# A change to a kernel

A Trainium2 kernel in Tile for eight cores. Each change is traced through the code before it is run; then its result is given, and at the end why.

## The inputs

From the reference program:

~~~python
D_MODEL = 2048
BATCH = 1
SEQ = 256
DEPTH = 1
EPS = 1e-6
D_MIX = D_MODEL
D_CONV = D_MIX // 4
CONV_WIDTH = 31
D_GLA = D_MIX // 2
GLA_HEADS = 4
GLA_DK = D_GLA // 2 // GLA_HEADS
GLA_DV = D_GLA // GLA_HEADS
GLA_KEY = GLA_HEADS * GLA_DK
GLA_RANK = 16
GLA_GATE_NORMALIZER = 16.0
GLA_CHUNK = 64
D_FOX = D_MIX - D_CONV - D_GLA
FOX_HEADS = 4
FOX_DH = D_FOX // FOX_HEADS
FOX_BLOCK = 128
IN_SPLITS = (D_CONV, D_CONV, GLA_KEY, GLA_KEY, D_GLA, D_GLA, GLA_RANK, D_FOX, D_FOX, D_FOX, FOX_HEADS)
D_IN = 2 * D_CONV + 2 * GLA_KEY + 2 * D_GLA + GLA_RANK + 3 * D_FOX + FOX_HEADS
N_GROUPS = 4
EXPERTS_PER_GROUP = 8
D_EXPERT = D_MODEL // 4
TOP_K_INNER = 2
kernel_name = 'hymba_style_conv_gla_fox_hmoe'
_drawn_inputs = setup_float32
def setup_float32(seed: int = 0) -> dict:
    key = jax.random.key(0)
    ks = jax.random.split(key, 24)
    f32 = jnp.float32
    nrm = lambda k, shape, s: jax.random.normal(k, shape, f32) * s
    L = DEPTH
    return {
        'x': nrm(ks[0], (BATCH, SEQ, D_MODEL), 1.0),
        'norm1_g': 1.0 + nrm(ks[1], (L, D_MODEL), 0.02),
        'w_in': nrm(ks[2], (L, D_MODEL, D_IN), D_MODEL ** -0.5),
        'conv_w': nrm(ks[3], (L, CONV_WIDTH, D_CONV), CONV_WIDTH ** -0.5),
        'conv_b': nrm(ks[4], (L, D_CONV), 0.01),
        'conv_ln_g': 1.0 + nrm(ks[5], (L, D_CONV), 0.02),
        'conv_ln_b': nrm(ks[6], (L, D_CONV), 0.01),
        'gla_w2': nrm(ks[7], (L, GLA_RANK, GLA_KEY), GLA_RANK ** -0.5),
        'gla_b2': nrm(ks[8], (L, GLA_KEY), 0.01),
        'gla_norm_g': 1.0 + nrm(ks[9], (L, GLA_DV), 0.02),
        'fox_f_b': 2.0 + nrm(ks[10], (L, FOX_HEADS), 0.5),
        'w_out': nrm(ks[11], (L, D_MIX, D_MODEL), D_MIX ** -0.5),
        'norm2_g': 1.0 + nrm(ks[12], (L, D_MODEL), 0.02),
        'router_group_w': nrm(ks[13], (L, D_MODEL, N_GROUPS), D_MODEL ** -0.5),
        'router_group_b': nrm(ks[14], (L, N_GROUPS), 0.01),
        'router_expert_w': nrm(ks[15], (L, N_GROUPS, D_MODEL, EXPERTS_PER_GROUP), D_MODEL ** -0.5),
        'router_expert_b': nrm(ks[16], (L, N_GROUPS, EXPERTS_PER_GROUP), 0.01),
        'ffn_w_gate': nrm(ks[17], (L, N_GROUPS, EXPERTS_PER_GROUP, D_MODEL, D_EXPERT), D_MODEL ** -0.5),
        'ffn_w_up': nrm(ks[18], (L, N_GROUPS, EXPERTS_PER_GROUP, D_MODEL, D_EXPERT), D_MODEL ** -0.5),
        'ffn_w_down': nrm(ks[19], (L, N_GROUPS, EXPERTS_PER_GROUP, D_EXPERT, D_MODEL), D_EXPERT ** -0.5),
        'final_norm_g': 1.0 + nrm(ks[20], (D_MODEL,), 0.02),
    }
def setup_float32(seed=0):
    import zlib
    import numpy as np
    out = dict(_drawn_inputs(seed))
    spreads = {}
    factors = {'conv_b': 5.547,
     'conv_ln_g': 17.144,
     'conv_ln_b': 34.989,
     'gla_b2': 24.744,
     'gla_norm_g': 13.041,
     'router_group_b': 14.442,
     'router_expert_b': 14.041,
     'final_norm_g': 8.21,
     'fox_f_b': 3.196,
     'norm2_g': 4.461}
    for name, (base, spread) in spreads.items():
        noise = np.random.default_rng([zlib.crc32(name.encode()), seed]).standard_normal(out[name].shape)
        drawn = base * np.exp(spread * noise) if base else spread * noise
        out[name] = __import__('jax').numpy.asarray(drawn.astype(out[name].dtype))
    for name, factor in factors.items():
        out[name] = (out[name] * factor).astype(out[name].dtype)
    return out
def setup_inputs():
    return {k: jnp.asarray(v).astype(jnp.bfloat16) for k, v in setup_float32(0).items()}
~~~

## The kernel

This version passes the check below. Parts that the changes do not touch are left out, as marked.

~~~python
from contextlib import ExitStack
from concourse import mybir
import concourse.bass as bass
from concourse.replica_groups import get_cc_xor_peer_info
F32 = mybir.dt.float32
F16 = mybir.dt.float16
BF = mybir.dt.bfloat16
I32 = mybir.dt.int32
ALU = mybir.AluOpType
ACTF = mybir.ActivationFunctionType
AX = mybir.AxisListType
ET = mybir.EngineType
EPS = 1e-6
GROUPS = [list(range(8))]
ALL8 = ("core_a", "core_b", "hbm")
BIG = 1e30
CAP = 64
NW, NL = 6, 3
OUTSTANDING = 4
def input_shard_spec():
    ex = (None, ("core_a", "core_b"), "hbm", None, None)
    return {"w_out": (None, ALL8, None), "ffn_w_gate": ex, "ffn_w_up": ex, "ffn_w_down": ex}
def kernel(tc, ins, outs):
    nc = tc.nc
    V, A, G, PE, SP = nc.vector, nc.scalar, nc.gpsimd, nc.tensor, nc.sync
    out = outs[0]
    pid = nc.partition_id()
    role = (pid // 2 + 1) // 2
    def ts2(eng, o, i, s1, s2, op0, op1):
        return eng.tensor_scalar(out=o, in0=i, scalar1=s1, scalar2=s2, op0=op0, op1=op1)
    with ExitStack() as st, nc.allow_low_precision(reason="0/1 sums and fp16 values"):
        cst = st.enter_context(tc.sbuf_pool(name="cst", bufs=1))
# ... lines 33 to 35 left out
        def bank(dt=F32):
            return psp.tile([128, 512 if dt == F32 else 1024], dt, name="bk", tag="bk")
        compute = {e: role for e in (ET.PE, ET.Activation, ET.DVE, ET.Pool)}
        tc.switch_hint(compute, 3, "role")
        mhalf = cst.tile([128, 2], F32, name="mhalf")
        G.memset(mhalf[:], -0.5)
        def dep(a, b, cls):
            a, b = (getattr(x, "ins", x) for x in (a, b))
            tc.add_manual_dep(a, b.name, mybir.DependencyInfo(cls, mybir.DependencyReason.DATA), reason="order")
        def order_after(a, b):
            dep(a, b, mybir.DependencyClass.NoSync)
        def rsq(o):
            return G.tensor_tensor(out=o, in0=o, in1=mhalf[0:o.shape[0], 0:o.shape[1]], op=ALU.pow)
        early = tc.sbuf_pool(name="early", bufs=1)
        ep = early.__enter__()
        xt = ep.tile([128, 2, 2048], BF, name="xt")
        for i in range(2):
            (A if i else SP).dma_start(out=xt[:, i, :], in_=ins["x"][0, i * 128:(i + 1) * 128, :])
        pa = cst.tile([20, 128], BF, name="pa")
        SP.dma_start(out=pa[0:16, :], in_=ins["norm1_g"][0].rearrange("(k p) -> k p", p=128))
        cwa = ep.tile([31, 512], BF, name="cwa")
        w2a = ep.tile([16, 512], BF, name="w2a")
        pb = cst.tile([26, 128], BF, name="pb")
        cvb = cst.tile([1, 512], BF, name="cvb")
        fb = cst.tile([1, 4], BF, name="fb")
        def row_params(names, r0):
            for name, n in names:
                SP.dma_start(out=pb[r0:r0 + n, :], in_=ins[name][0].rearrange("(k p) -> k p", p=128))
                r0 += n
        w0 = ep.tile([128, 16, 256], BF, name="w0")
        w1 = ep.tile([128, 16, 256], BF, name="w1")
        w2 = ep.tile([128, 16, 256], BF, name="w2")
        w3 = ep.tile([128, 8, 16], BF, name="w3")
        win = ins["w_in"][0]
        def snap(v, hi):
            return SP.snap(nc.s_assert_within(v, 0, hi, skip_runtime_bounds_check_because="a function of the core index, in range for all 8"))
        def wl(dst, off, rows=slice(None)):
            n = dst.shape[2]
            SP.dma_start(out=dst, in_=win[rows, bass.ds(snap(off, 5652 - n), n)].rearrange("(k p) c -> p k c", p=128))
        me = SP.partition_id()
        ph, h2 = snap(me % 2, 1), snap(me // 2, 3)
        rr = snap((h2 + 1) // 2, 2)
        fox = snap(rr // 2, 1)
        gla = snap(rr - 2 * fox, 1)
        wl(w3[:], 4096 + 1540 * fox, bass.ds(snap(1024 * ph, 1024), 1024))
        wl(w0[:], 256 * ph + gla * (768 + 256 * ph + 256 * h2) + 4112 * fox)
        SP.dma_start(out=cwa[:], in_=ins["conv_w"][0])
        SP.dma_start(out=pa[16:20, :], in_=ins["gla_b2"][0].rearrange("(k p) -> k p", p=128))
        SP.dma_start(out=w2a[:], in_=ins["gla_w2"][0])
        g2w = ep.tile([2, 1024], BF, name="g2w")
# ... lines 86 to 93 left out
        wo = mid.tile([128, 2, 2048], BF, name="wo", tag="m8", bufs=3)
        SP.dma_start(out=wo[:], in_=ins["w_out"][0].rearrange("(k p) c -> p k c", p=128))
        wrg = cst.tile([128, 2, 32], BF, name="wrg")
        wre = cst.tile([128, 4, 2, 64], BF, name="wre")
        rbb = cst.tile([32, 36], BF, name="rbb")
        g2r = cst.tile([128, 2, 8], BF, name="g2r")
        fgb = cst.tile([128, 512], BF, name="fgb")
        fgr = cst.tile([4, 512], BF, name="fgr")
# ... lines 102 to 108 left out
        def sdma(o, i):
            d = SP.dma_start(out=o, in_=i)
            if len(hist) >= OUTSTANDING:
                dep(d, hist[-OUTSTANDING], mybir.DependencyClass.Sync)
            hist.append(d)
            if small and len(hist) > 2:
                o, i = small.pop(0)
                SP.dma_start(out=o, in_=i)
        def load_w(t, idx):
            if idx < 8:
                src, c0, width = (wg_d, wu_d)[idx // 4], 0, 512
            else:
                src, c0, width = wd_d, 512 * (idx - 8), 512 if idx < 11 else 256
            step = 1024 // width
            for c in range(0, 512, width):
                for kk in range(4):
                    r0 = 128 * kk + (512 * (idx % 4) if idx < 8 else 0)
                    for e in range(0, 4, step):
                        sdma(t[:, 4 * kk + e:4 * kk + e + step, c:c + width], src[e:e + step, r0:r0 + 128, c0 + c:c0 + c + width].rearrange("e p c -> p e c"))
        W = []
        for idx in range(NW):
            t = wts.tile([128, 16, 512], BF, name="wt", tag="wt")
            load_w(t, idx)
            W.append(t)
        ones = cst.tile([128, 128], F32, name="ones")
        V.memset(ones[:], 1.0)
        idf = cst.tile([128, 128], F32, name="idf")
        G.affine_select(out=idf[:], in_=ones[:], pattern=[[-1, 128]], compare_op=ALU.is_equal, fill=0.0, base=0, channel_multiplier=1)
        idh = cst.tile([128, 128], F16, name="idh")
        V.tensor_copy(idh[:], idf[:])
        idb = cst.tile([128, 128], BF, name="idb")
        V.tensor_copy(idb[:], idf[:])
        pidv = nc.vector.partition_id()
        peh = nc.tensor.partition_id() % 2
        selx = cst.tile([128, 2, 32], BF, name="selx")
        V.memset(selx[:], 0.0)
        for i in range(2):
            V.tensor_copy(selx[:, i, 16 * i:16 * i + 16], idb[:, bass.ds(pidv * 16, 16)])
        sel = cst.tile([128, 2, 32], F16, name="sel")
        V.memset(sel[:], 0.0)
        for i in range(2):
            V.tensor_reduce(out=sel[:, i, 16 * i:16 * i + 16], in_=idf[:].rearrange("p (r a) -> p a r", a=16), axis=AX.X, op=ALU.add)
        tj = cst.tile([128, 32], F32, name="tj")
        V.tensor_reduce(out=tj[:], in_=idf[:].rearrange("p (j t) -> p t j", j=4), axis=AX.X, op=ALU.add)
        zt = cst.tile([128, 512], BF, name="zt")
        G.memset(zt[:], 0.0)
        last_pe = [None]
        def keep_warm(n):
            b = bank()
            for _ in range(n):
                d = PE.matmul(b[:], zt[:, 0:128], zt[:], start=True, stop=True)
                if last_pe[0] is not None:
                    order_after(d, last_pe[0])
                last_pe[0] = d
        selj = cst.tile([4, 4, 32], BF, name="selj")
        V.tensor_copy(selj[:], idb[0:4, 0:4].unsqueeze(2).to_broadcast([4, 4, 32]))
        own = cst.tile([128, 1], F32, name="own")
        V.tensor_reduce(out=own[:], in_=selx[:, 0, :], axis=AX.X, op=ALU.add)
        hT = ep.tile([128, 16, 256], F16, name="hT")
        sq = hT[:].rearrange("p k t -> p (k t)").rearrange("p (i d) -> p i d", i=2)
        ss = cst.tile([128, 2, 2], F32, name="ss")
        rs1 = cst.tile([128, 2], F32, name="rs1")
        dgx = cst.tile([128, 2, 128], F16, name="dgx")
        paf = cst.tile([128, 20], F32, name="paf")
        g1f = paf[:, 0:16]
        keep_warm(20)
        bks = [bank() for _ in range(8)]
        for i in range(2):
# ... lines 177 to 180 left out
            rsq(rs1[:, i:i + 1])
            V.tensor_scalar(out=dgx[:, i, :], in0=idh[:], scalar1=rs1[:, i:i + 1], scalar2=None, op0=ALU.mult)
            if i == 0:
                PE.transpose(bks[7][:].bitcast(BF)[:, 0:20], pa[:], idb[0:20, 0:20])
# ... lines 185 to 187 left out
        cwr = ep.tile([31, 256], BF, name="cwr")
        V.tensor_copy(cwr[:], cwa[:, bass.ds((pidv % 2) * 256, 256)])
        for b in range(8):
            v = bks[b][:].rearrange("p (k t) -> p k t", k=2)
            if b % 2 == 0:
                V.tensor_tensor(out=hT[:, 2 * b:2 * b + 2, :], in0=v, in1=g1f[:, 2 * b:2 * b + 2].unsqueeze(2).to_broadcast([128, 2, 256]), op=ALU.mult)
            else:
                for kk in range(2):
                    A.mul(hT[:, 2 * b + kk, :], v[:, kk, :], g1f[:, 2 * b + kk:2 * b + kk + 1])
        cwT = ep.tile([128, 2, 31], BF, name="cwT")
        bt = bank(BF)
        for c in range(2):
            PE.transpose(bt[:, 32 * c:32 * c + 31], cwr[:, 128 * c:128 * c + 128], idb[0:31, 0:31])
        V.tensor_scalar(out=cwT[:], in0=bt[:, 0:64].rearrange("p (c w) -> p c w", c=2)[:, :, 0:31], scalar1=0.5, scalar2=None, op0=ALU.mult)
        pcf = cst.tile([128, 8], F32, name="pcf")
        pbf = cst.tile([128, 26], F32, name="pbf")
        g2f = pbf[:, 10:26]
        def late_params():
            bt = bank(BF)
            PE.transpose(bt[:, 0:26], pb[:], idb[0:26, 0:26])
            V.tensor_copy(pbf[:], bt[:, 0:26])
        ut = cst.tile([128, 128], F32, name="ut")
        G.affine_select(out=ut[:], in_=ones[:], pattern=[[1, 128]], compare_op=ALU.is_gt, fill=0.0, base=0, channel_multiplier=-1)
        iot = cst.tile([128, 2, 4, 32], F16, name="iot")
        G.iota(iot[:], pattern=[[32, 2], [0, 4], [1, 32]], base=0, channel_multiplier=0, allow_small_or_imprecise_dtypes=True)
        msk = ep.tile([128, 2, 64], F32, name="msk")
# ... lines 214 to 216 left out
        rst = ep.tile([128, 4, 64], F32, name="rst")
        G.memset(rst[:], 1.0)
        G.memset(rst[:, :, 0:1], 0.0)
        one2 = ep.tile([2, 256], F32, name="one2")
        G.memset(one2[:], 1.0)
        one1 = ep.tile([1, 256], F16, name="one1")
        G.memset(one1[:], 1.0)
        mneg = ep.tile([128, 128], BF, name="mneg")
        G.affine_select(out=mneg[:], in_=zt[:, 0:128], pattern=[[-1, 128]], compare_op=ALU.is_ge, fill=-BIG, base=0, channel_multiplier=1)
        rsc = cst.tile([128, 2], F32, name="rsc")
        stt = mid.tile([128, 4], F32, name="stt")
        G.memset(stt[:], 0.0)
        mix = mid.tile([128, 2, 256], F16, name="mix")
        stall = mid.tile([128, 8, 4], F32, name="stall")
        yc = ep.tile([128, 2, 256], F32, name="yc")
        byt = []
        def tok(i):
            return byt[i][:, 0:264].rearrange("p (c n) -> p c n", c=2)
        def proj_cm(dst, w, c0, n):
            for k in range(16):
                PE.matmul(dst, w[:, k, c0:c0 + n], hT[:, k, :], start=(k == 0), stop=(k == 15))
        def proj_tm(dst, w, tiles=range(2)):
            for i in tiles:
                for k in range(16):
                    PE.matmul(dst[:, 256 * i:256 * i + 256], hT[:, k, 128 * i:128 * i + 128], w[:, k, :], start=(k == 0), stop=(k == 15))
        xo = cst.tile([128, 512], BF, name="xo")
        def residual():
            bx = bank()
            for i in range(2):
                for j in range(4):
                    PE.matmul(bx[32 * j:32 * j + 32, :], selx[:, i, :], xt[:, i, 512 * j:512 * j + 512], start=(i == 0), stop=(i == 1), tile_position=(0, 32 * j))
            A.copy(xo[:], bx[:])
            bt = bank(BF)
            for c in range(8):
                last_pe[0] = PE.transpose(bt[:, 2 * c:2 * c + 2], g2w[:, c::8], idb[0:2, 0:2])
            V.tensor_copy(g2r[:], bt[:, 0:16].rearrange("p (c q) -> p q c", c=8))
        qk = ep.tile([128, 3, 256], F16, name="qk")
        ba = bank()
        for c in range(2):
            proj_cm(ba[:, 256 * c:256 * c + 256], w0, 128 * c, 128)
        A.copy(qk[:, 0:2, :], ba[:].rearrange("p (c t) -> p c t", c=2))
        low = ep.tile([16, 2, 256], F32, name="low")
        bl = bank()
        for k in range(8):
            PE.matmul(bl[0:16, 0:256], w3[:, k, :], hT[:, bass.ds(peh * 8 + k, 1), :].rearrange("p o t -> p (o t)"), start=(k == 0), stop=(k == 7))
        A.copy(low[:, 0, :], bl[0:16, 0:256])
        part = mid.tile([128, 4, 2, 512], F16, name="part", tag="m8", bufs=3)
        recv = mid.tile([128, 4, 2, 512], F16, name="recv", tag="m8", bufs=3)
        stc = ExitStack()
        cc = stc.enter_context(tc.collective(replica_groups=GROUPS, shared_outs=[stall[:], recv[:], qk[:, 2, :], low[:, 1, :]], sems=4, stream="st"))
        for arm in tc.SwitchCoreId([ET.Pool], n=128):
            peer = get_cc_xor_peer_info(arm.logical, 1, node_id_4=arm.node_id_4)
            for dst, src in ((qk[:, 2, :], qk[:, 1 - arm.logical % 2, :]), (low[:, 1, :], low[:, 0, :])):
                cc.remote_dma(dst, src, remote_sem=cc.sems[3], pid=peer.peer_pid,
                              routing_id=peer.peer_routing_id, dma_engine_mask=peer.peer_dma_mask)
        cc.wait_inc(cc.sems[3], 2 * peer.peer_dma_mask.bit_count(), acquire=[qk[:, 2, :], low[:, 1, :]])
        def conv_arm():
            byt.extend([bank(), bank()])
            with tc.sbuf_pool(name="c1", bufs=1) as c1:
                dg = c1.tile([128, 2, 31, 130], BF, name="dg")
                for c in range(2):
                    e = V if c == 0 else G
                    e.tensor_tensor(out=dg[:, c, :, 0:128], in0=idb[:].unsqueeze(1).to_broadcast([128, 31, 128]),
                                    in1=cwT[:, c].unsqueeze(2).to_broadcast([128, 31, 128]), op=ALU.mult)
                    e.tensor_scalar(out=dg[:, c, :, 128], in0=cwT[:, c], scalar1=1.0 / 512, scalar2=None, op0=ALU.mult)
                th = c1.tile([128, 2, 256], F32, name="th")
                up = c1.tile([128, 2, 286], F16, name="up")
                V.memset(up[:, :, 0:30], 0.0)
                cbr = c1.tile([1, 2, 132], F32, name="cbr")
                V.tensor_copy(cbr[:, :, 0:128], cvb[:, bass.ds((pidv % 2) * 256, 256)].rearrange("o (c n) -> o c n", c=2))
                V.tensor_reduce(out=cbr[:, :, 128], in_=cbr[:, :, 0:128], axis=AX.X, op=ALU.add)
                V.tensor_scalar(out=cbr[:, :, 128], in0=cbr[:, :, 128], scalar1=1.0 / 512, scalar2=None, op0=ALU.mult)
                for c in range(2):
                    bg = bank()
                    proj_cm(bg[:, 0:256], w1, 128 * c, 128)
                    A.activation(th[:, c], bg[:, 0:256], ACTF.Tanh, scale=0.5)
                    V.scalar_tensor_tensor(out=up[:, c, 30:286], in0=th[:, c], scalar=1.0, in1=ba[:, 256 * c:256 * c + 256], op0=ALU.add, op1=ALU.mult)
                late_params()
                for n in range(2):
                    V.tensor_scalar(out=pcf[:, 2 * n:2 * n + 2], in0=pbf[:, bass.ds(4 * n + (pidv % 2) * 2, 2)], scalar1=0.5, scalar2=None, op0=ALU.mult)
                for c in range(2):
                    for i in range(2):
                        o = byt[i][:, 132 * c:132 * c + 129]
                        for w in range(31):
                            PE.matmul(o, up[:, c, 128 * i + w:128 * i + w + 128], dg[:, c, w, 0:129], start=(w == 0), stop=False)
                        last_pe[0] = PE.matmul(o, ones[0:1, :], cbr[:, c, 0:129], start=False, stop=True)
                        if c == 1:
                            V.tensor_reduce(out=stt[:, 2 * i:2 * i + 1], in_=tok(i)[:, :, 128], axis=AX.X, op=ALU.add)
                            A.activation(yc[:, i].rearrange("p (c n) -> p c n", c=2), tok(i)[:, :, 0:128], ACTF.Square, scale=512 ** -0.5, accum_out=stt[:, 2 * i + 1:2 * i + 2])
                residual()
                keep_warm(16)
        def conv_end():
            with tc.sbuf_pool(name="c2", bufs=1) as c2:
                s4 = c2.tile([128, 2, 2], F32, name="s4")
                V.tensor_reduce(out=s4[:].rearrange("p i s -> p (i s)"), in_=stall[:].rearrange("p r f -> p f r"), axis=AX.X, op=ALU.add)
                m2 = c2.tile([128, 2], F32, name="m2")
# ... lines 313 to 316 left out
                ynt = c2.tile([128, 2, 256], F16, name="ynt")
                bt = [bank(F16), bank(F16)]
                for i in range(2):
                    ts2(V, ynt[:, i].rearrange("p (c n) -> p c n", c=2), tok(i)[:, :, 0:128], s4[:, i, 0:1], m2[:, i:i + 1], ALU.subtract, ALU.mult)
                    for c in range(2):
                        PE.transpose(bt[c][:, 128 * i:128 * i + 128], ynt[:, i, 128 * c:128 * c + 128], idh[:])
                keep_warm(4)
                ysg = c2.tile([128, 2, 256], F32, name="ysg")
                tanh = lambda c: A.activation(ysg[:, c], bt[c][:, 0:256], ACTF.Tanh, scale=pcf[:, c:c + 1], bias=pcf[:, 2 + c:3 + c])
# ... lines 326 to 329 left out
        def gla_arm():
            with tc.sbuf_pool(name="gl", bufs=1) as gl:
                alt = gl.tile([16, 256], F16, name="alt")
                bz = bank()
                w2g = gl.tile([16, 128], BF, name="w2g")
                V.tensor_copy(w2g[:], w2a[:, bass.ds((pidv + 2) % 4 * 128, 128)])
                V.tensor_copy(pcf[:, 0:1], paf[:, bass.ds(16 + (pidv + 2) % 4, 1)])
                bv_ = bank()
                proj_tm(bv_, w1, (0,))
# ... lines 339 to 344 left out
                za = gl.tile([128, 256], F32, name="za")
                zm = gl.tile([128, 256], F32, name="zm")
# ... lines 347 to 351 left out
                cum = gl.tile([128, 4, 64], F32, name="cum")
                V.tensor_tensor_scan(cum[:].rearrange("p n c -> p (n c)"), rst[:].rearrange("p n c -> p (n c)"), zm[:], 0.0, ALU.mult, ALU.add)
                ec = gl.tile([128, 4, 64], F32, name="ec")
                ei = gl.tile([128, 4, 64], F32, name="ei")
                ke = gl.tile([128, 4, 64], F32, name="ke")
# ... lines 357 to 361 left out
                qd = gl.tile([128, 256], F32, name="qd")
                ki = gl.tile([128, 256], F32, name="ki")
                ked = gl.tile([128, 256], F16, name="ked")
                par = pidv % 2
                kT = qk[:, bass.ds(2 - par, 1), :].rearrange("p o t -> p (o t)")
                V.tensor_tensor(out=ked[:], in0=kT, in1=fl(ke), op=ALU.mult)
                V.tensor_tensor(out=ki[:], in0=kT, in1=fl(ei), op=ALU.mult)
                V.scalar_tensor_tensor(out=qd[:], in0=qk[:, bass.ds(par * 2, 1), :].rearrange("p o t -> p (o t)"), scalar=128 ** -0.5, in1=fl(ec), op0=ALU.mult, op1=ALU.mult)
                late_params()
                vt = gl.tile([128, 2, 256], F16, name="vt")
# ... lines 372 to 375 left out
                ket = gl.tile([128, 2, 128], F16, name="ket")
# ... lines 377 to 380 left out
                att = gl.tile([128, 2, 128], F16, name="att")
                V.tensor_tensor(out=att[:], in0=bat[:, 0:256].rearrange("p (i c) -> p i c", i=2),
                                in1=msk[:].rearrange("p b c -> p (b c)").unsqueeze(1).to_broadcast([128, 2, 128]), op=ALU.mult)
                S = [None]
                for n in range(3):
# ... lines 386 to 388 left out
                    s = gl.tile([128, 256], F32, name=f"s{n}")
# ... lines 390 to 395 left out
                gs = gl.tile([128, 2, 256], F32, name="gs")
# ... lines 397 to 399 left out
                osq = gl.tile([128, 2, 256], F32, name="osq")
                bo = [bank(), bank()]
                bss = bank()
                for c in range(2):
                    for i in range(2):
                        o0 = 128 * i
                        PE.matmul(bo[c][:, o0:o0 + 128], vt[:, i, 128 * c:128 * c + 128], att[:, i, :], start=True, stop=True)
                        for b in range(2):
                            n = 2 * i + b
                            if n == 0:
                                continue
                            PE.matmul(bo[c][:, o0 + 64 * b:o0 + 64 * b + 64], S[n][:, 128 * c:128 * c + 128], qd[:, 64 * n:64 * n + 64],
                                      start=False, stop=True, skip_group_check=True)
                    V.scalar_tensor_tensor(out=mix[:, c], in0=gs[:, c], scalar=pbf[:, 8 + c:9 + c], in1=bo[c][:, 0:256], op0=ALU.mult, op1=ALU.mult)
                    A.activation(osq[:, c], bo[c][:, 0:256], ACTF.Square, scale=1.0 / 16)
                for i in range(2):
                    for c in range(2):
                        PE.matmul(bss[:, i:i + 1], osq[:, c, 128 * i:128 * i + 128], ones[:, 0:1], start=(c == 0), stop=(c == 1))
                ts2(V, rsc[:], bss[:, 0:2], EPS, 4.0, ALU.add, ALU.mult)
                rsq(rsc[:])
        def fox_arm():
            with tc.sbuf_pool(name="fx", bufs=1) as fx:
                hsel = fx.tile([2, 2, 128], F32, name="hsel")
                V.tensor_copy(hsel[:], idf[0:2, 0:2].unsqueeze(2).to_broadcast([2, 2, 128]))
                bkk, bvv = bank(), bank()
                fb2 = fx.tile([1, 2], BF, name="fb2")
                V.tensor_copy(fb2[:], fb[:, bass.ds((pidv % 2) * 2, 2)])
                bf_ = bank()
                proj_cm(bkk[:, 0:256], w1, 0, 128)
                fsel = fx.tile([16, 2], F32, name="fsel")
                V.tensor_copy(fsel[:], idf[0:16, bass.ds(pidv % 2 * 2 + 12, 2)])
                fs = fx.tile([16, 256], F32, name="fs")
                V.tensor_tensor(out=fs[:], in0=low[:, 0, :], in1=low[:, 1, :], op=ALU.add)
                PE.matmul(bf_[0:2, 0:256], fsel[:], fs[:], start=True, stop=False)
                PE.matmul(bf_[0:2, 0:256], fb2[:], one1[:], start=False, stop=True)
                fa = fx.tile([2, 256], F32, name="fa")
                fm = fx.tile([2, 256], F32, name="fm")
                A.activation(fa[:], bf_[0:2, 0:256], ACTF.Abs)
                V.tensor_scalar(out=fm[:], in0=bf_[0:2, 0:256], scalar1=0.0, scalar2=None, op0=ALU.min)
                A.activation(fa[:], fa[:], ACTF.Exp, scale=-1.0)
                A.activation(fa[:], fa[:], ACTF.Ln, bias=1.0)
                V.tensor_tensor(out=fm[:], in0=fa[:], in1=fm[:], op=ALU.subtract)
                nF = fx.tile([2, 256], F32, name="nF")
                V.tensor_tensor_scan(nF[:], one2[:], fm[:], 0.0, ALU.mult, ALU.add)
                proj_cm(bkk[:, 256:512], w1, 128, 128)
                proj_tm(bvv, w2)
                kT = fx.tile([128, 2, 256], F16, name="kT")
                V.tensor_scalar(out=kT[:], in0=bkk[:].rearrange("p (c t) -> p c t", c=2), scalar1=128 ** -0.5, scalar2=None, op0=ALU.mult)
                scs = {}
                for i in range(2):
                    n = 128 * (i + 1)
                    sc = bank()
                    for h in range(2):
                        o0 = n * h
                        PE.matmul(sc[:, o0:o0 + n], qk[:, h, 128 * i:128 * i + 128], kT[:, h, 0:n], start=True, stop=False)
                        PE.matmul(sc[:, o0 + n - 128:o0 + n], idb[:], mneg[:], start=False, stop=False, skip_group_check=True)
                        PE.matmul(sc[:, o0:o0 + n], hsel[:, h, :], nF[:, 0:n], start=False, stop=True)
                        scs[h, i] = sc[:, o0:o0 + n]
                late_params()
                phs = {}
                for i in range(2):
                    n = 128 * (i + 1)
                    for h in range(2):
                        mx = fx.tile([128, 1], F32, name=f"mx{h}{i}")
                        V.tensor_reduce(out=mx[:], in_=scs[h, i], axis=AX.X, op=ALU.max, negate=True)
                        pe_ = fx.tile([128, 256], F32, name=f"pe{h}{i}")
                        sm = fx.tile([128, 1], F32, name=f"sm{h}{i}")
                        A.activation(pe_[:, 0:n], scs[h, i], ACTF.Exp, bias=mx[:], accum_out=sm[:])
                        V.reciprocal(sm[:], sm[:])
                        p_ = fx.tile([128, 256], F16, name=f"ph{h}{i}")
                        V.tensor_scalar(out=p_[:, 0:n], in0=pe_[:, 0:n], scalar1=sm[:], scalar2=None, op0=ALU.mult)
                        phs[h, i] = p_
                vt = fx.tile([128, 2, 256], F16, name="vt")
                A.copy(vt[:], bvv[:].rearrange("p (i e) -> p i e", i=2))
                bp = bank(F16)
                blk = {}
                for h in range(2):
                    for i in range(2):
                        for j in range(i + 1):
                            nb = len(blk)
                            PE.transpose(bp[:, 128 * nb:128 * nb + 128], phs[h, i][:, 128 * j:128 * j + 128], idh[:])
                            blk[h, i, j] = nb
                pT = fx.tile([128, 6, 128], F16, name="pT")
                V.tensor_copy(pT[:], bp[:, 0:768].rearrange("p (n t) -> p n t", n=6))
                bo = bank()
                for h in range(2):
                    for i in range(2):
                        for j in range(i + 1):
                            PE.matmul(bo[:, 256 * h + 128 * i:256 * h + 128 * i + 128], vt[:, j, 128 * h:128 * h + 128], pT[:, blk[h, i, j], :],
                                      start=(j == 0), stop=(j == i))
                    V.tensor_copy(mix[:, h], bo[:, 256 * h:256 * h + 256])
        wr = cst.tile([128, 16, 36], F32, name="wr")
        def router_weights(after):
            g2q = g2r[:].rearrange("p q c -> p (q c)")
            srcs = [(0, 4, wrg[:])] + [(4 + 8 * g, 8, wre[:, g]) for g in range(4)]
            for c, n, src in srcs:
                d = G.tensor_tensor(out=wr[:, :, c:c + n], in0=src.rearrange("p q (c e) -> p (q c) e", c=8), in1=g2q.unsqueeze(2).to_broadcast([128, 16, n]), op=ALU.mult)
                dep(d, after, mybir.DependencyClass.Sync)
        def stats_exchange():
            inc = cc.remote_dma_broadcast_einops(stall[:], stt[:], remote_sem=cc.sems[0], repeat="R p f -> S p R f")
            cc.wait_inc(cc.sems[0], inc, acquire=[stall[:]])
        def project_out(scaled):
            for half in range(2):
                for j in (2 * half, 2 * half + 1):
                    for i in range(2):
                        b = bank()
                        for kt in range(2):
                            PE.matmul(b[:], mix[:, kt, 128 * i:128 * i + 128], wo[:, kt, 512 * j:512 * j + 512], start=(kt == 0), stop=(kt == 1))
                        if i == 0 and scaled:
                            last_v = V.tensor_scalar(out=part[:, j, i, :], in0=b[:], scalar1=rsc[:, 0:1], scalar2=None, op0=ALU.mult)
                        elif i == 0:
                            last_v = V.tensor_copy(part[:, j, i, :], b[:])
                        elif scaled:
                            A.mul(part[:, j, i, :], b[:], rsc[:, 1:2])
                        else:
                            A.copy(part[:, j, i, :], b[:])
                fl = lambda t: t[:, 2 * half:2 * half + 2].rearrange("p j i f -> p (j i f)")
                inc = cc.remote_dma_broadcast_einops(fl(recv), fl(part), remote_sem=cc.sems[1 + half], rearrange="R (S a) x -> S (R a) x", sizes=dict(a=16))
                cc.wait_inc(cc.sems[1 + half], inc, acquire=[recv[:, 2 * half:2 * half + 2]])
            router_weights(last_v)
        for r in tc.Switch(compute, 3, hint="role"):
            if r == 0:
                conv_arm()
                stats_exchange()
                conv_end()
            else:
                stats_exchange()
                (gla_arm if r == 1 else fox_arm)()
                residual()
            project_out(r == 1)
        stc.close()
        early.__exit__(None, None, None)
        def alltoall(dst, src, stream):
            with tc.collective(replica_groups=GROUPS, shared_outs=[dst], sems=1, stream=stream) as cc:
                inc = cc.remote_dma_broadcast_einops(dst, src, remote_sem=cc.sems[0], rearrange="R (S a) x -> S (R a) x", sizes=dict(a=16))
                cc.wait_inc(cc.sems[0], inc, acquire=[dst])
        def allgather(dst, src, stream):
            with tc.collective(replica_groups=GROUPS, shared_outs=[dst], sems=1, stream=stream) as cc:
                inc = cc.remote_dma_broadcast_einops(dst, src, remote_sem=cc.sems[0], repeat="R (i a) d -> S (R a) i d", sizes=dict(a=16))
                cc.wait_inc(cc.sems[0], inc, acquire=[dst])
        keep_warm(16)
        b = bank()
        order_after(PE.matmul(b[:], selj[:].rearrange("q j t -> q (j t)"), fgr[:], start=True, stop=True), last_pe[0])
        A.copy(fgb[:], b[:])
        late = st.enter_context(tc.sbuf_pool(name="late", bufs=1, reuse_waits="tile"))
        for idx in range(NW, NW + NL):
            t = late.tile([128, 16, 512], BF, name=f"wl{idx}")
            load_w(t, idx)
            W.append(t)
        x1f = late.tile([128, 512], F32, name="x1f")
        x1h = late.tile([128, 512], F16, name="x1h")
        xT = late.tile([128, 8, 64], F32, name="xT")
        scr = xT[:].rearrange("p c t -> p (c t)")
        ssj = late.tile([128, 1], F32, name="ssj")
# ... lines 554 to 556 left out
        for half in range(2):
            for i in range(2):
                for j in (2 * half, 2 * half + 1):
                    PE.matmul(b[32 * j:32 * j + 32, :], sel[:, i, :], recv[:, j, i, :], start=False, stop=(i == 1), tile_position=(0, 32 * j))
        keep_warm(5)
        V.tensor_copy(x1f[:], b[:])
        A.copy(x1h[:], b[:])
        A.activation(scr, b[:], ACTF.Square, scale=2048 ** -0.5, accum_out=ssj[:])
        rx = mid.tile([128, 8, 512], F16, name="rx", tag="m8", bufs=3)
        def gather_rows(dst, src, stream):
            with tc.collective(replica_groups=GROUPS, shared_outs=[dst], sems=1, stream=stream) as cc:
                inc = cc.remote_dma_broadcast_einops(dst, src, remote_sem=cc.sems[0], repeat="R (q a) f -> S (R a) q f", sizes=dict(a=16))
                cc.wait_inc(cc.sems[0], inc, acquire=[dst])
        gather_rows(rx[:], x1h[:], "ag")
        NM = 40
        meta = late.tile([32, NM], F32, name="meta")
        G.memset(meta[:], 0.0)
        cols = idf[:].rearrange("p (q b t) -> p b q t", q=2, b=2)
        for h in range(2):
# ... lines 576 to 580 left out
            (A.copy if h else V.tensor_copy)(xT[:, 4 * h:4 * h + 4], bt[:, 0:256].rearrange("p (c t) -> p c t", c=4))
        bl = bank()
        PE.matmul(bl[0:32, 36:37], tj[:], ssj[:], start=True, stop=True)
        rstd = meta[:, 36:37]
        ts2(V, rstd, bl[0:32, 36:37], EPS, None, ALU.add, ALU.bypass)
        rsq(rstd)
        bl = bank()
        for c in range(8):
            for q in range(2):
                PE.matmul(bl[32 * q:32 * q + 32, 0:36], xT[:, c, 32 * q:32 * q + 32], wr[:, 8 * q + c, :], start=(c == 0), stop=(c == 7), tile_position=(0, 32 * q))
        lj = late.tile([64, 36], F32, name="lj")
        V.tensor_copy(lj[:], bl[0:64, 0:36])
        bl = bank()
        PE.matmul(bl[0:32, 0:36], tj[0:64, :], lj[:], start=True, stop=True)
        keep_warm(22)
        lg = late.tile([32, 36], F32, name="lg")
        V.scalar_tensor_tensor(out=lg[:], in0=bl[0:32, 0:36], scalar=rstd, in1=rbb[:], op0=ALU.mult, op1=ALU.add)
        sm = late.tile([32, 16], F32, name="smr")
        V.tensor_reduce(out=sm[:, 0:1], in_=lg[:, 0:4], axis=AX.X, op=ALU.max)
        gp = late.tile([32, 4], F32, name="gp")
        ts2(V, gp[:], lg[:, 0:4], sm[:, 0:1], -BIG, ALU.is_lt, ALU.mult)
        ge = late.tile([32, 4], F32, name="ge")
        ts2(V, sm[:, 5:6], sm[:, 0:1], -1.0, None, ALU.mult, ALU.bypass)
        A.activation(ge[:], lg[:, 0:4], ACTF.Exp, bias=sm[:, 5:6], accum_out=sm[:, 1:2])
        el = late.tile([32, 4, 8], F32, name="el")
        V.tensor_tensor(out=el[:], in0=lg[:, 4:36].rearrange("p (g e) -> p g e", g=4), in1=gp[:].unsqueeze(2).to_broadcast([32, 4, 8]), op=ALU.add)
        elf = el[:].rearrange("p g e -> p (g e)")
        t8 = late.tile([32, 8], F32, name="t8")
        V.max(t8[:], elf)
        ts2(V, sm[:, 2:3], t8[:, 0:1], -1.0, None, ALU.mult, ALU.bypass)
        ee = late.tile([32, 32], F32, name="ee")
        A.activation(ee[:], elf, ACTF.Exp, bias=sm[:, 2:3])
# ... lines 613 to 615 left out
        V.scalar_tensor_tensor(out=ee[:], in0=elf, scalar=t8[:, 1:2], in1=ee[:], op0=ALU.is_ge, op1=ALU.mult)
        V.tensor_scalar(out=meta[:, 0:32], in0=ee[:], scalar1=sm[:, 4:5], scalar2=None, op0=ALU.mult)
        rm = late.tile([128, 2, NM], F32, name="rm")
        allgather(rm[:], meta[:], "agm")
        cw = late.tile([128, 2, 4], F32, name="cw")
        mk = late.tile([128, 2, 4], F32, name="mk")
        V.tensor_scalar(out=mk[:], in0=rm[:, :, bass.ds(pidv * 4, 4)], scalar1=0.0, scalar2=None, op0=ALU.is_gt)
        bp = bank()
        PE.matmul(bp[:, 0:8], ut[:], mk[:].rearrange("p i e -> p (i e)"), start=True, stop=True)
        PE.matmul(bp[:, 4:8], ones[:], mk[:, 0, :], start=False, stop=True, skip_group_check=True)
        V.tensor_copy(cw[:], rm[:, :, bass.ds(pidv * 4, 4)])
        bc = bank()
        PE.matmul(bc[0:1, 0:8], ones[:, 0:1], mk[:].rearrange("p i e -> p (i e)"), start=True, stop=True)
        keep_warm(4)
        pos = late.tile([128, 2, 4], F32, name="pos")
        ts2(V, pos[:], mk[:], -1024.0, 1024.0, ALU.mult, ALU.add)
        V.tensor_tensor(out=pos[:], in0=pos[:], in1=bp[:, 0:8].rearrange("p (i e) -> p i e", i=2), op=ALU.add)
        oh = late.tile([128, 2, 2, 4, 32], F16, name="oh")
        ohr = late.tile([128, 2, 256], F16, name="ohr")
        for i in range(2):
            V.tensor_tensor(out=oh[:, i], in0=iot[:], in1=pos[:, i, :].unsqueeze(1).unsqueeze(3).to_broadcast([128, 2, 4, 32]), op=ALU.is_equal)
            V.tensor_scalar(out=ohr[:, i, :], in0=oh[:, i].rearrange("p a e s -> p (a e s)"), scalar1=rm[:, i, 36:37], scalar2=None, op0=ALU.mult)
        xg = part[:].rearrange("p j i f -> p (j i f)").rearrange("p (k n) -> p k n", k=16)
        for q in range(8):
# ... lines 640 to 650 left out
        cmx = late.tile([1, 6], F32, name="cmx")
        cov = late.tile([1, 1], I32, name="cov")
        V.tensor_reduce(out=cmx[:, 0:4], in_=bc[0:1, 0:8].rearrange("p (i e) -> p e i", i=2), axis=AX.X, op=ALU.add)
        V.tensor_reduce(out=cmx[:, 4:5], in_=cmx[:, 0:4], axis=AX.X, op=ALU.max)
        V.tensor_scalar(out=cov[:], in0=cmx[:, 4:5], scalar1=float(CAP), scalar2=None, op0=ALU.is_gt)
        ov_engines = (ET.PE, ET.Activation, ET.DVE, ET.Pool, ET.SP)
        over = nc.values_load(cov[0:1, 0:1], engines=list(ov_engines), min_val=0, max_val=1)
# ... lines 658 to 660 left out
        ohT = late.tile([128, 2, 2, 128], F16, name="ohT")
# ... lines 662 to 671 left out
        for idx in range(NW + NL, 12):
            t = wts.tile([128, 16, 512], BF, name="wt", tag="wt")
# ... lines 674 to 680 left out
        hT = late.tile([128, 2, 4, 128], F16, name="hTe")
        bt = bank(F16)
        for p in range(2):
            sg = tmp.tile([128, 512], F32, name="sg", tag="sg")
            A.activation(sg[:], bg[p][:], ACTF.Silu)
            h = tmp.tile([128, 512], F16, name="hh", tag="hh")
            V.tensor_tensor(out=h[:], in0=sg[:], in1=bu[p][:], op=ALU.mult)
            for fc in range(4):
                PE.transpose(bt[:, 512 * p + 128 * fc:512 * p + 128 * fc + 128], h[:, 128 * fc:128 * fc + 128], idh[:])
            keep_warm(4 if p == 0 else 2)
            (A.copy if p else V.tensor_copy)(hT[:, p].rearrange("f c s -> f (c s)"), bt[:, 512 * p:512 * p + 512])
        def overflow():
            with tc.sbuf_pool(name="ovp", bufs=1) as op:
                ha = part[:].rearrange("p j i f -> p (j i f)").rearrange("p (m t) -> p m t", m=16)
                dg = op.tile([128, 2, 128], F16, name="dg")
                cwo = op.tile([128, 2, 4], F16, name="cwo")
                mo = op.tile([128, 2, 4], F32, name="mo")
                V.tensor_scalar(out=mo[:], in0=pos[:], scalar1=float(CAP), scalar2=None, op0=ALU.is_ge)
                V.tensor_tensor(out=cwo[:], in0=mo[:], in1=cw[:], op=ALU.mult)
                for i in range(2):
                    V.tensor_scalar(out=dg[:, i, :], in0=idh[:], scalar1=rm[:, i, 36:37], scalar2=None, op0=ALU.mult)
                for k in range(16):
                    b = bank()
                    for i in range(2):
                        PE.matmul(b[:, 128 * i:128 * i + 128], rx[:, 2 * (k // 4) + i, 128 * (k % 4):128 * (k % 4) + 128], dg[:, i, :], start=True, stop=True)
                    V.tensor_scalar(out=xa[:, k, :], in0=b[:, 0:256], scalar1=g2f[:, k:k + 1], scalar2=None, op0=ALU.mult)
                for e in range(4):
                    bcw = bank()
                    for i in range(2):
                        PE.matmul(bcw[:, 128 * i:128 * i + 128], cwo[:, i, e:e + 1].to_broadcast([128, 128]), idh[:], start=True, stop=True)
                    cb = op.tile([128, 256], F32, name="cb", tag="cb")
                    V.tensor_copy(cb[:], bcw[:, 0:256])
                    acc = []
                    for src in (wg_d, wu_d):
                        bb = [bank() for _ in range(2)]
                        for half in range(2):
                            for fc in range(2):
                                for kq in range(4):
                                    wp = tmp.tile([128, 4, 128], BF, name="wp", tag="hh")
# ... lines 720 to 725 left out
                    for half in range(2):
                        so = tmp.tile([128, 2, 256], F32, name="so", tag="sg")
# ... lines 728 to 730 left out
                for j in range(4):
                    bb = [bank() for _ in range(2)]
                    for m in range(16):
                        wp = tmp.tile([128, 512], BF, name="wq", tag="hh")
# ... lines 735 to 740 left out
        xa = wts.tile([128, 16, 256], F16, name="xa", tag="wt")
        zall = wts.tile([128, 8, 512], F16, name="zall", tag="wt")
        rf = late.tile([32, 2], F32, name="rf")
        rfa = late.tile([128, 2, 1], F32, name="rfa")
        late_w = late.tile([1, 1], BF, name="late_w")
        ss2 = late.tile([128, 2], F32, name="ss2")
        G.memset(ss2[:], 0.0)
        junk = late.tile([128, 2, 1], F32, name="junk")
        warm = late.tile([1, 1], F32, name="warm")
        ccs = []
        def send(dst, src, n, **pattern):
            cc = ccs[0]
            inc = cc.remote_dma_broadcast_einops(dst, src, remote_sem=cc.sems[n], sizes=dict(a=16), **pattern)
            cc.wait_inc(cc.sems[n], inc, acquire=[dst])
        chunks = [(0, 0, 512), (1, 0, 512), (2, 0, 512), (3, 0, 256), (3, 256, 256)]
        def gather_chunk(js, n):
            send(zall[:, 2 * js[0]:2 * js[-1] + 2, :], x1h[32 * js[0]:32 * js[-1] + 32, :], n, repeat="R (q a) d -> S (R a) q d")
        def reduce_chunk(js, c0, w):
            bz = bank()
            r, c = slice(32 * js[0], 32 * js[-1] + 32), slice(c0, c0 + w)
            for i in range(2):
                for j in js:
                    d = PE.matmul(bz[32 * j:32 * j + 32, 0:w], sel[:, i, :], recv[:, j, i, c], start=(i == 0), stop=(i == 1), tile_position=(0, 32 * j))
                    order_after(d, last_pe[0])
            acc = ss2[r, c0 // 256:c0 // 256 + 1]
            def square(on_act=True):
                if on_act:
                    return A.activation(scr[r, c], bz[r, 0:w], ACTF.Square, scale=2048 ** -0.5, accum_out=acc)
                z = tmp.tile([128, 512], F32, name="z", tag="sg")
                V.tensor_copy(z[r, 0:w], bz[r, 0:w])
                return V.scalar_tensor_tensor(out=scr[r, c], in0=z[r, 0:w], scalar=1.0 / 2048, in1=z[r, 0:w], op0=ALU.mult, op1=ALU.mult, accum_out=acc)
            def gain():
                return V.tensor_tensor(out=x1h[r, c], in0=bz[r, 0:w], in1=fgb[r, c], op=ALU.mult)
            return square, gain
        def finish():
            A.activation(warm[:], ones[0:1, 0:1], ACTF.Sqrt)
# ... lines 777 to 779 left out
            def up(n, fcs=range(4)):
                j, c0, w = chunks[n]
                if n not in ups:
                    ups[n] = [bank(), bank()]
                for fc in fcs:
                    for p in range(2):
                        for e in range(4):
                            PE.matmul(ups[n][p][32 * e:32 * e + 32, 0:w], hT[:, p, fc, 32 * e:32 * e + 32], W[8 + j][:, 4 * fc + e, c0:c0 + w],
                                      start=(fc == 0), stop=(fc == 3), tile_position=(0, 32 * e))
            def evac(n):
                w = chunks[n][2]
                ys[n] = []
                for p in range(2):
                    y = tmp.tile([128, 512], F16, name="ysb", tag=f"ysb{p}")
                    (V.tensor_copy if p and n == end else A.copy)(y[:, 0:w], ups[n][p][:, 0:w])
                    ys[n].append(y)
            def scatter(n):
# ... lines 797 to 801 left out
                for i in range(2):
                    on_act = i == 1 and n == end
                    for p in range(2):
                        last_pe[0] = PE.matmul(bs[i][:, 0:w], ohT[:, p, i, :], ys[n][p][:, 0:w], start=(p == 0 and not on_act), stop=(p == 1))
                    if on_act:
                        A.copy(part[:, j, i, c], bs[i][:, 0:w])
# ... lines 808 to 833 left out
            for c0 in (0, 256):
                square, gain = reduce_chunk((3,), c0, 256)
                square()
                rest.append(gain)
            bl = bank()
            for n in range(2):
                PE.matmul(bl[0:32, 0:1], tj[:], ss2[:, n:n + 1], start=(n == 0), stop=(n == 1))
            rf_op = ts2(V, rf[:, 0:1], bl[0:32, 0:1], EPS, None, ALU.add, ALU.bypass)
            send(rfa[:], rf[:, 0:1], 6, repeat="R (i a) d -> S (R a) i d")
            for gain in rest:
# ... lines 844 to 850 left out
            for i, j0, j1 in pieces:
# ... lines 852 to 854 left out
                else:
                    V.tensor_scalar(out=dst, in0=src, scalar1=rfa[:, i], scalar2=None, op0=ALU.mult)
            for i, j0, j1 in pieces:
                on_sp = not i and j0 < 2
# ... lines 859 to 861 left out
        with tc.collective(replica_groups=GROUPS, shared_outs=[recv[:], zall[:], rfa[:], junk[:]], sems=9, stream="fin") as cc:
            ccs.append(cc)
            for r in tc.Switch({e: over for e in ov_engines}, 2, hint="over"):
                if r == 0:
                    V.tensor_scalar(out=rx[:], in0=rx[:], scalar1=own[:], scalar2=None, op0=ALU.mult)
                else:
                    overflow()
                finish()
~~~

## The check

Each version is built for the chip and then run in the instruction-level simulator with its race detector on. The run must end, and the outputs must be finite and agree with the reference within bounds. A version can fail by a data race, a semaphore race, a deadlock, NaN or inf, wrong values, a read of memory that it has not written, or a refusal by the build. The simulator fills memory that was never written with NaN and refuses most reads of bytes that still belong to an earlier tile. Tile gives a tile its slot at its first write; tiles of one tag take their slots in the order in which the code first writes them, while other ready work may be reordered; a deadlock over slots is found when the kernel is built. The race detector takes semaphore waits and drains, with what follows from them, as order. Queue order serves between TensorE's matmuls and transposes, except in the row-tile case below; on another engine it does not order a compute instruction's write after an earlier compute instruction's read, whatever the distance. It also counts as data races, when nothing orders them, two engines on one PSUM bank and 32-partition quadrant, reads included; two matmuls from different row tiles of one tiling mode into one bank and quadrant; and two Pool instructions in which different Q7 cores both read or both write the same 16 partitions, the cores being counted from each operand's start partition. A wait on an engine's compute instruction covers its earlier compute instructions. Most reads of SBUF or PSUM bytes last written under another tensor's name are refused, padding included.

## Change 1, to the kernel above

~~~diff
--- before.py
+++ after.py
@@ -139,7 +139,6 @@
         idb = cst.tile([128, 128], BF, name="idb")
         V.tensor_copy(idb[:], idf[:])
         pidv = nc.vector.partition_id()
-        peh = nc.tensor.partition_id() % 2
         selx = cst.tile([128, 2, 32], BF, name="selx")
         V.memset(selx[:], 0.0)
         for i in range(2):
@@ -258,7 +257,7 @@
         low = ep.tile([16, 2, 256], F32, name="low")
         bl = bank()
         for k in range(8):
-            PE.matmul(bl[0:16, 0:256], w3[:, k, :], hT[:, bass.ds(peh * 8 + k, 1), :].rearrange("p o t -> p (o t)"), start=(k == 0), stop=(k == 7))
+            PE.matmul(bl[0:16, 0:256], w3[:, k, :], hT[:, bass.ds(pid % 2 * 8 + k, 1), :].rearrange("p o t -> p (o t)"), start=(k == 0), stop=(k == 7))
         A.copy(low[:, 0, :], bl[0:16, 0:256])
         part = mid.tile([128, 4, 2, 512], F16, name="part", tag="m8", bufs=3)
         recv = mid.tile([128, 4, 2, 512], F16, name="recv", tag="m8", bufs=3)
@@ -415,6 +414,7 @@
                 for i in range(2):
                     for c in range(2):
                         PE.matmul(bss[:, i:i + 1], osq[:, c, 128 * i:128 * i + 128], ones[:, 0:1], start=(c == 0), stop=(c == 1))
+                keep_warm(10)
                 ts2(V, rsc[:], bss[:, 0:2], EPS, 4.0, ALU.add, ALU.mult)
                 rsq(rsc[:])
         def fox_arm():
@@ -456,6 +456,7 @@
                         PE.matmul(sc[:, o0:o0 + n], hsel[:, h, :], nF[:, 0:n], start=False, stop=True)
                         scs[h, i] = sc[:, o0:o0 + n]
                 late_params()
+                keep_warm(6)
                 phs = {}
                 for i in range(2):
                     n = 128 * (i + 1)
@@ -479,6 +480,7 @@
                             nb = len(blk)
                             PE.transpose(bp[:, 128 * nb:128 * nb + 128], phs[h, i][:, 128 * j:128 * j + 128], idh[:])
                             blk[h, i, j] = nb
+                keep_warm(3)
                 pT = fx.tile([128, 6, 128], F16, name="pT")
                 V.tensor_copy(pT[:], bp[:, 0:768].rearrange("p (n t) -> p n t", n=6))
                 bo = bank()
@@ -525,8 +527,9 @@
             else:
                 stats_exchange()
                 (gla_arm if r == 1 else fox_arm)()
+            project_out(r == 1)
+            if r:
                 residual()
-            project_out(r == 1)
         stc.close()
         early.__exit__(None, None, None)
         def alltoall(dst, src, stream):
~~~

### Trace

1. Hunks in order.
 - `peh` is dropped. The `bl` projection indexes `hT` with `pid % 2 * 8 + k` on PE.
 - gla_arm gains `keep_warm(10)` after the `bss` matmuls: one `bk` bank, ten matmuls on `zt`.
 - fox_arm gains `keep_warm(6)` after `late_params()`: one bank.
 - fox_arm gains `keep_warm(3)` after the probability transposes: one bank.
 - In the Switch, arms 1 and 2 call `residual()` after `project_out(r == 1)`. Arm 0 keeps its `residual()` inside `conv_arm`. Touched: `bx`, `xo`, `bt`, `g2r`, `last_pe`.

2. Index. `pid % 2 * 8 + k` parses as `(pid % 2) * 8 + k`. Core 0: k=0 gives 0, k=4 gives 4, k=7 gives 7. Core 1: 8, 12, 15. The `hT` dimension is 16, so the access stays inside, and the values equal those of `peh * 8 + k`. Does `pid` have a value on PE? `compute = {e: role for e in (ET.PE, ...)}` already evaluates `role`, an expression of `pid`, on PE. `w3` was loaded with rows `1024 * ph`, and 1024 rows are 8 blocks of 128, so weights and activations still pair. This closes.

3. The added warm matmuls: who writes what they read? `G.memset(zt[:], 0.0)` covers all 512 columns before any call. Operands are `[128,128]` and `[128,512]` bf16, with output `[128,512]` F32: one 2 KiB bank, legal for PE. Nobody reads `b`, and `start=True, stop=True` opens no group that another tile shares.

4. Do the added banks starve the `bk` tag? `bks = [bank() for _ in range(8)]` implies eight slots. In fox at `keep_warm(6)` the tiles that may be held are `ba`, which arm 0 still reads, `bvv`, two `sc`, `late_params`' `bt` and the new `b`: six, as `bkk` and `bf_` have been read on the way to `sc`. At `keep_warm(3)`: `ba`, `bvv` (its `A.copy(vt[:]...)` is already traced), `bp` and `b`. In gla: `ba`, `bo[0]`, `bo[1]`, `bss`, `b`; several bank users of gla_arm are left out, so its total is not formed. Each new tile's release depends only on its own matmuls, so no cycle appears in the printed code.

5. Ordering edges. The first new `keep_warm` in gla calls `order_after(d, last_pe[0])`, where `last_pe[0]` was last set while arm 0 was traced (printed: `keep_warm(4)` in conv_end). In fox it names arm 1's `residual()` transpose. These are NoSync edges on one engine, from a block traced earlier to one traced later, so they point forward. How the builder treats an edge between sibling arms is not shown and is not used for the verdict.

6. The moved `residual()`. It writes two things: `xo` by `A.copy(xo[:], bx[:])`, and `g2r` by `V.tensor_copy(g2r[:], bt[:, 0:16]...)`. Does anything inside `project_out` read either? Its matmuls read `mix` and `wo`, its evacuations read `rsc`, and its sends read `part`; none of these is `xo`. Its last line is `router_weights(last_v)`, which begins `g2q = g2r[:].rearrange("p q c -> p (q c)")` and multiplies with `in1=g2q.unsqueeze(2).to_broadcast([128, 16, n])`. So `project_out` reads `g2r`.

7. The read by arm. Arm 0: `conv_arm()` calls `residual()`, so `g2r` is written before `project_out(False)`. Arm 1: `stats_exchange()`, `gla_arm()`, `project_out(True)` with five Pool multiplies reading `g2r`, then `residual()` writing it. Arm 2 is the same. With `role = (pid // 2 + 1) // 2`: pids 0,1 give 0; pids 2,3,4,5 give 1; pids 6,7 give 2. Six of eight cores take the reversed order.

8. Can the scheduler put the write first? Dependencies follow trace order: the Pool reads come before the Vector write in these arms, so the edge is write-after-read and holds the write back. `dep(d, after, ...)` ties the multiplies to `last_v` only, which has no link to `g2r`. The write traced in arm 0 does not execute on a core that takes arm 1 or 2.

9. Is there another writer of `g2r`? It is a tile in `cst` (`bufs=1`), declared beside `fgr`, and the only printed write is in `residual()`, from transposes of `g2w`. Lines 102 to 108 are left out, but a full write there would make the copy in `residual()` idle. The six cores therefore read 16 values per partition that no executed instruction wrote. The fill is NaN, so `wr` would be NaN in all 36 columns, and through the router matmul `lg` and the routing as well.

10. The rest of the move. `xo` is used after the Switch, and `residual()` still precedes `early.__exit__`, so `xt` remains held. `last_pe[0]` is still set in the arm for `keep_warm(16)`. Nothing further fails there.

11. Weighing. The index and the warm banks close. The move reverses producer and consumer of `g2r` on pids 2 to 7, certain on every schedule. The first event is the Pool multiply for `wr[:, :, 0:4]` reading never-written `g2r`; NaN in `wr` is its consequence and the nearest alternative label. The forecast is a read of unwritten memory.

Verdict before the run: it reads memory that it has not written, or goes out of bounds (chance of passing: 3 in 100).

### Result

The version deadlocked.

~~~text
concourse.bass_interp.DeadlockException: Deadlock detected!
Core 0, ins I-736, BassTileSwitchBlock from kernel.py::522 deadlocked waiting for instruction I-1270, InstMatmult from kernel.py::250 to start in instruction I-736
Core 0, ins I-736, BassTileSwitchBlock from kernel.py::522 deadlocked waiting for instruction I-992, InstMatmult from kernel.py::158 to start in instruction I-736
Core 0, ins I-1507, BassTilePoolBoundary (release boundary of pool early) from kernel.py::534 deadlocked waiting for instruction I-746, InstTensorScalarPtr from kernel.py::280 to complete in instruction I-1507
Core 0, ins I-1507, BassTilePoolBoundary (release boundary of pool early) from kernel.py::534 deadlocked waiting for instruction I-1325, InstMatmult from kernel.py::236 to complete in instruction I-1507
Core 0, ins I-1507, BassTilePoolBoundary (release boundary of pool early) from kernel.py::534 deadlocked waiting for instruction I-998, InstTensorScalarPtr from kernel.py::328 to complete in instruction I-1507
Core 0, ins I-1507, BassTilePoolBoundary (release boundary of pool early) from kernel.py::534 deadlocked waiting for instruction I-1502, InstMatmult from kernel.py::250 to complete in instruction I-1507
Core 0, ins I-1507, BassTilePoolBoundary (release boundary of pool early) from kernel.py::534 deadlocked waiting for instruction I-1100, InstMatmult from kernel.py::236 to complete in instruction I-1507
Core 0, ins I-1507, BassTilePoolBoundary (release boundary of pool early) from kernel.py::534 deadlocked waiting for instruction I-1075, InstMatmult from kernel.py::240 to complete in instruction I-1507
Core 0, ins I-1507, BassTilePoolBoundary (release boundary of pool early) from kernel.py::5
~~~

## Trying a fix

Line 522 is the role Switch, line 158 the `keep_warm` matmul, line 250 the transpose in `residual()`. I-992 is the last of conv_end's `keep_warm(4)`, in arm 0; I-1270 is arm 1's last `residual()` transpose. The added `keep_warm(10)` and `keep_warm(6)` call `order_after` on these through `last_pe[0]`, so block I-736 waits for instructions inside itself. The pool-boundary lines follow from that; the message is cut. A repair must give each arm's first warm matmul a predecessor in its own arm: the `bss` and `hsel` matmuls precede the two calls and keep their placement. Resetting `last_pe` would drop the `order_after` edge. Step 6's `g2r` fault, from the moved `residual()`, remains behind this, so `router_weights` must follow `residual()`.

~~~diff
--- before.py
+++ after.py
@@ -414,5 +414,5 @@
                 for i in range(2):
                     for c in range(2):
-                        PE.matmul(bss[:, i:i + 1], osq[:, c, 128 * i:128 * i + 128], ones[:, 0:1], start=(c == 0), stop=(c == 1))
+                        last_pe[0] = PE.matmul(bss[:, i:i + 1], osq[:, c, 128 * i:128 * i + 128], ones[:, 0:1], start=(c == 0), stop=(c == 1))
                 keep_warm(10)
                 ts2(V, rsc[:], bss[:, 0:2], EPS, 4.0, ALU.add, ALU.mult)
@@ -454,5 +454,5 @@
                         PE.matmul(sc[:, o0:o0 + n], qk[:, h, 128 * i:128 * i + 128], kT[:, h, 0:n], start=True, stop=False)
                         PE.matmul(sc[:, o0 + n - 128:o0 + n], idb[:], mneg[:], start=False, stop=False, skip_group_check=True)
-                        PE.matmul(sc[:, o0:o0 + n], hsel[:, h, :], nF[:, 0:n], start=False, stop=True)
+                        last_pe[0] = PE.matmul(sc[:, o0:o0 + n], hsel[:, h, :], nF[:, 0:n], start=False, stop=True)
                         scs[h, i] = sc[:, o0:o0 + n]
                 late_params()
@@ -519,5 +519,5 @@
                 inc = cc.remote_dma_broadcast_einops(fl(recv), fl(part), remote_sem=cc.sems[1 + half], rearrange="R (S a) x -> S (R a) x", sizes=dict(a=16))
                 cc.wait_inc(cc.sems[1 + half], inc, acquire=[recv[:, 2 * half:2 * half + 2]])
-            router_weights(last_v)
+            return last_v
         for r in tc.Switch(compute, 3, hint="role"):
             if r == 0:
@@ -528,7 +528,8 @@
                 stats_exchange()
                 (gla_arm if r == 1 else fox_arm)()
-            project_out(r == 1)
+            last_v = project_out(r == 1)
             if r:
                 residual()
+            router_weights(last_v)
         stc.close()
         early.__exit__(None, None, None)
~~~

Every warm matmul inside an arm now follows a matmul of the same arm, traced before it, so no edge reaches a sibling arm. `g2r` is written in every arm before the five Pool multiplies read it, and `last_v` belongs to the same arm. No bank or tile is added: fox still holds about six of eight banks. What remains is the edge from the join's `keep_warm(16)`, as in the passing kernel, the left-out bank users of gla_arm, and `pid` on PE. Chance of passing: 85 in 100.

The patched version passed the check.

The run confirms that the patched version builds and passes; it was not run on a chip. No run tested the `last_pe` lines and the `router_weights` move separately. A predecessor in the same arm is not the only repair: setting `last_pe[0]` to `None` at the start of arms 1 and 2 would also remove the edges to sibling arms, but would leave the first warm matmul of each arm without an `order_after` edge. The patch cures the fault for the check and keeps every hunk of the change. In arms 1 and 2 the five router multiplies now wait for the moved `residual()`. Another place for that mend is the `g2r` half of `residual()`, kept before `project_out`.

## Why change 1 failed

The whole Switch is scheduled as one unit, so an edge between sibling arms becomes the block waiting for its own content. That reading comes from the message. The passing kernel had no printed `keep_warm` call in arms 1 and 2, in arm 0 that arm's own `residual()` sets `last_pe[0]` first, and `keep_warm(16)` after the join points out of a block already placed.

For `g2r`, an arm's reader needs a write that its core executes first: one traced earlier in the same arm, or before the Switch.

On a chip. The build stops while the instructions are being ordered, so no program exists and nothing reaches a chip.

The trace in hindsight. Step 5 went wrong. It found both edges, then held that they "point forward" and set the builder's treatment aside. `for r in tc.Switch(compute, 3, hint="role")` makes the arms alternatives on one core, so an instruction of arm 1 cannot be ordered after one that arm 0 alone issues. The Switch, the Python list `last_pe` and `order_after` are all printed, so that conflict was visible.

Step 4 also erred where it concluded that "no cycle appears in the printed code". Each new tile's release does depend only on that tile's own matmuls, but the first matmul of `keep_warm(10)` and the first of `keep_warm(6)` each carried an edge to a sibling arm. The first of `keep_warm(3)` is ordered only after a matmul of its own arm.

Steps 6 to 9 named a second fault, in `g2r`. The printed order supports it, but no run showed it: the first build stopped earlier, and the patched version already had the cure. Step 11 ranked this run-time read first, although a deadlock in the build comes before any read, and its statement that the warm banks close repeats the error of step 4.

To carry over. When a call that adds a manual dependency through a Python variable is put into a Switch arm, list which arm last set that variable. An edge to an instruction of a sibling arm makes the Switch block wait for itself.
